# Attention head-pair loop re-pipelined across PE, ACT and DVE: value products delayed by one pair, second stick-breaking weight buffer, MoBA transpose bank moved

A Trainium2 kernel in raw Bass, reviewed for correctness before it was run.

## The reference

~~~python
import math
import jax, jax.numpy as jnp
from jax import lax
import numpy as np
D_MODEL = 1024
BATCH = 1
SEQ = 256
DEPTH = 1
HEAD_DIM = 64
MOBA_HEADS = 8
SB_HEADS = 8
MOBA_WIDTH = MOBA_HEADS * HEAD_DIM
SB_WIDTH = SB_HEADS * HEAD_DIM
MOBA_BLOCK = 256
MOBA_TOPK = 3
MOBA_Q_CHUNK = 16
SB_Q_BLOCK = 128
MEM_TOKENS = 256
X_HEADS = 4
X_HEAD_DIM = 128
X_WIDTH = X_HEADS * X_HEAD_DIM
D_FF = 4 * D_MODEL
IN_COLS = 3 * MOBA_WIDTH + 3 * SB_WIDTH + 2 * D_MODEL
RMS_EPS = 1e-6
NEG = -1e30
kernel_name = "hybrid_moba_stickbreak_gated_block"
def rmsnorm(x, g):
    x32 = x.astype(jnp.float32)
    y = x32 * lax.rsqrt(jnp.mean(x32 * x32, axis=-1, keepdims=True) + RMS_EPS)
    return (y * g.astype(jnp.float32)).astype(x.dtype)
def split_heads(t, n):
    B, S, _ = t.shape
    return t.reshape(B, S, n, -1).transpose(0, 2, 1, 3)
def merge_heads(t):
    B, H, S, dh = t.shape
    return t.transpose(0, 2, 1, 3).reshape(B, S, H * dh)
def alibi_slopes(n_heads):
    return jnp.asarray([2.0 ** (-8.0 * (h + 1) / n_heads) for h in range(n_heads)], dtype=jnp.float32)
def moba_attention(q, k, v):
    B, H, S, dh = q.shape
    scale = dh ** -0.5
    nb = -(-S // MOBA_BLOCK)
    pad = nb * MOBA_BLOCK - S
    kp = jnp.pad(k, ((0, 0), (0, 0), (0, pad), (0, 0)))
    vp = jnp.pad(v, ((0, 0), (0, 0), (0, pad), (0, 0)))
    kb = kp.reshape(B, H, nb, MOBA_BLOCK, dh)
    vb = vp.reshape(B, H, nb, MOBA_BLOCK, dh)
    k_mean = jnp.mean(kb.astype(jnp.float32), axis=3)
    slopes = alibi_slopes(H)
    topk = min(MOBA_TOPK, nb)
    nc = S // MOBA_Q_CHUNK
    q_chunks = q.reshape(B, H, nc, MOBA_Q_CHUNK, dh).transpose(2, 0, 1, 3, 4)
    bi = jnp.arange(B)[:, None, None, None]
    hi = jnp.arange(H)[None, :, None, None]
    blk_ar = jnp.arange(MOBA_BLOCK)
    def chunk(args):
        c, qx = args
        start = c * MOBA_Q_CHUNK
        t = (start + jnp.arange(MOBA_Q_CHUNK)).astype(jnp.int32)
        blk = start // MOBA_BLOCK
        qx32 = qx.astype(jnp.float32)
        gate = jnp.einsum('bhqd,bhnd->bhqn', qx32, k_mean)
        gate = jnp.where(jnp.arange(nb) < blk, gate, NEG)
        _, idx = lax.top_k(gate, topk)
        valid = idx < blk
        k_sel = kb[bi, hi, idx]
        v_sel = vb[bi, hi, idx]
        s_sel = jnp.einsum('bhqd,bhqnkd->bhqnk', qx, k_sel).astype(jnp.float32) * scale
        k_pos = idx[..., None] * MOBA_BLOCK + blk_ar
        dist = (t[None, None, :, None, None] - k_pos).astype(jnp.float32)
        s_sel = s_sel - slopes[None, :, None, None, None] * dist
        s_sel = jnp.where(valid[..., None], s_sel, NEG).reshape(B, H, MOBA_Q_CHUNK, topk * MOBA_BLOCK)
        k_own = lax.dynamic_slice_in_dim(kp, blk * MOBA_BLOCK, MOBA_BLOCK, axis=2)
        v_own = lax.dynamic_slice_in_dim(vp, blk * MOBA_BLOCK, MOBA_BLOCK, axis=2)
        own_pos = blk * MOBA_BLOCK + blk_ar
        d_own = (t[:, None] - own_pos[None, :]).astype(jnp.float32)
        s_own = jnp.einsum('bhqd,bhkd->bhqk', qx, k_own).astype(jnp.float32) * scale
        s_own = s_own - slopes[None, :, None, None] * d_own
        s_own = jnp.where(own_pos[None, :] <= t[:, None], s_own, NEG)
        p = jax.nn.softmax(jnp.concatenate([s_sel, s_own], axis=-1), axis=-1)
        p_sel = p[..., :topk * MOBA_BLOCK].reshape(B, H, MOBA_Q_CHUNK, topk, MOBA_BLOCK).astype(v.dtype)
        p_own = p[..., topk * MOBA_BLOCK:].astype(v.dtype)
        return (jnp.einsum('bhqnk,bhqnkd->bhqd', p_sel, v_sel)
                + jnp.einsum('bhqk,bhkd->bhqd', p_own, v_own))
    out = lax.map(chunk, (jnp.arange(nc, dtype=jnp.int32), q_chunks))
    return out.transpose(1, 2, 0, 3, 4).reshape(B, H, S, dh)
def stick_breaking_attention(q, k, v):
    B, H, S, dh = q.shape
    scale = dh ** -0.5
    outs = []
    for start in range(0, S, SB_Q_BLOCK):
        end = start + SB_Q_BLOCK
        qx = q[:, :, start:end]
        kx = k[:, :, :end]
        vx = v[:, :, :end]
        z = jnp.einsum('bhqd,bhkd->bhqk', qx, kx).astype(jnp.float32) * scale
        t = start + jnp.arange(SB_Q_BLOCK)
        s = jnp.arange(end)
        causal = s[None, :] < t[:, None]
        sp = jnp.where(causal, jax.nn.softplus(z), 0.0)
        log_rest = lax.cumsum(sp, axis=3, reverse=True) - sp
        a = jnp.where(causal, jnp.exp(jax.nn.log_sigmoid(z) - log_rest), 0.0)
        outs.append(jnp.einsum('bhqk,bhkd->bhqd', a.astype(v.dtype), vx))
    return jnp.concatenate(outs, axis=2)
def cross_attention(h, mem_n, w_q, w_kv, w_o):
    q = split_heads(h @ w_q, X_HEADS)
    kv = mem_n @ w_kv
    k = split_heads(kv[..., :X_WIDTH], X_HEADS)
    v = split_heads(kv[..., X_WIDTH:], X_HEADS)
    s = jnp.einsum('bhqd,bhkd->bhqk', q, k).astype(jnp.float32) * (X_HEAD_DIM ** -0.5)
    p = jax.nn.softmax(s, axis=-1).astype(v.dtype)
    return merge_heads(jnp.einsum('bhqk,bhkd->bhqd', p, v)) @ w_o
def setup_inputs(seed: int = 0) -> dict:
    key = jax.random.key(seed)
    ks = jax.random.split(key, 20)
    def w(k, shape, fan_in):
        return jax.random.normal(k, shape, jnp.float32) * (fan_in ** -0.5)
    def gain(k, shape):
        return 1.0 + 0.02 * jax.random.normal(k, shape, jnp.float32)
    L = DEPTH
    return {
        "x": jax.random.normal(ks[0], (BATCH, SEQ, D_MODEL), jnp.float32),
        "mem": jax.random.normal(ks[1], (BATCH, MEM_TOKENS, D_MODEL), jnp.float32),
        "g_mix": gain(ks[2], (L, D_MODEL)),
        "w_in": w(ks[3], (L, D_MODEL, IN_COLS), D_MODEL),
        "w_br_moba": w(ks[4], (L, MOBA_WIDTH, D_MODEL), MOBA_WIDTH),
        "w_br_sb": w(ks[5], (L, SB_WIDTH, D_MODEL), SB_WIDTH),
        "w_out": w(ks[6], (L, D_MODEL, D_MODEL), D_MODEL),
        "g_cross": gain(ks[7], (L, D_MODEL)),
        "g_mem": gain(ks[8], (L, D_MODEL)),
        "w_xq": w(ks[9], (L, D_MODEL, X_WIDTH), D_MODEL),
        "w_xkv": w(ks[10], (L, D_MODEL, 2 * X_WIDTH), D_MODEL),
        "w_xo": w(ks[11], (L, X_WIDTH, D_MODEL), X_WIDTH),
        "g_mlp": gain(ks[12], (L, D_MODEL)),
        "w_up": w(ks[13], (L, D_MODEL, D_FF), D_MODEL),
        "w_down": w(ks[14], (L, D_FF, D_MODEL), D_FF),
        "g_final": gain(ks[15], (D_MODEL,)),
    }
def reference(x, mem, g_mix, w_in, w_br_moba, w_br_sb, w_out, g_cross, g_mem,
              w_xq, w_xkv, w_xo, g_mlp, w_up, w_down, g_final):
    o1 = 3 * MOBA_WIDTH
    o2 = o1 + 3 * SB_WIDTH
    o3 = o2 + D_MODEL
    for l in range(DEPTH):
        h = rmsnorm(x, g_mix[l])
        proj = h @ w_in[l]
        qa = split_heads(proj[..., 0:MOBA_WIDTH], MOBA_HEADS)
        ka = split_heads(proj[..., MOBA_WIDTH:2 * MOBA_WIDTH], MOBA_HEADS)
        va = split_heads(proj[..., 2 * MOBA_WIDTH:o1], MOBA_HEADS)
        qb = split_heads(proj[..., o1:o1 + SB_WIDTH], SB_HEADS)
        kbh = split_heads(proj[..., o1 + SB_WIDTH:o1 + 2 * SB_WIDTH], SB_HEADS)
        vbh = split_heads(proj[..., o1 + 2 * SB_WIDTH:o2], SB_HEADS)
        gate_a = jax.nn.sigmoid(proj[..., o2:o3])
        gate_b = jax.nn.sigmoid(proj[..., o3:])
        y_a = merge_heads(moba_attention(qa, ka, va)) @ w_br_moba[l]
        y_b = merge_heads(stick_breaking_attention(qb, kbh, vbh)) @ w_br_sb[l]
        x = x + (gate_a * y_a + gate_b * y_b) @ w_out[l]
        x = x + cross_attention(rmsnorm(x, g_cross[l]), rmsnorm(mem, g_mem[l]),
                                w_xq[l], w_xkv[l], w_xo[l])
        u = rmsnorm(x, g_mlp[l]) @ w_up[l]
        x = x + jnp.square(jax.nn.relu(u)) @ w_down[l]
    return rmsnorm(x, g_final)
_drawn_inputs = setup_inputs
def setup_inputs(seed=0):
    import zlib
    import numpy as np
    out = dict(_drawn_inputs(seed))
    spreads = {}
    factors = {'g_mix': 5.273, 'g_cross': 8.0, 'g_mem': 8.0, 'g_mlp': 9.989, 'g_final': 8.056}
    for name, (base, spread) in spreads.items():
        noise = np.random.default_rng([zlib.crc32(name.encode()), seed]).standard_normal(out[name].shape)
        drawn = base * np.exp(spread * noise) if base else spread * noise
        out[name] = __import__('jax').numpy.asarray(drawn.astype(out[name].dtype))
    for name, factor in factors.items():
        out[name] = (out[name] * factor).astype(out[name].dtype)
    return out
~~~

## The kernel before

This version passed the check below.

Parts that the change does not touch are left out, as marked.

~~~python
import concourse.bass as bass
from concourse import mybir
from contextlib import ExitStack
P = 128
def weight_chunks(width, xw, d, ff):
    qkv, at = 3 * width, {}
    cols = [("w_in", 0, 8, base + 256 * j, 256) for base in (0, qkv) for j in range(4)]
    cols += [("w_in", 4 * j, 4, base, 512) for base in (2 * width, qkv + 2 * width) for j in range(2)]
    at["gate"] = len(cols)
    cols += [("w_in", 0, 8, 2 * qkv + 256 * j, 256) for j in range(2 * d // 256)]
    mem_k = [("w_xkv", 0, 8, 256 * j, 256) for j in range(2)]
    mem_v = [("w_xkv", 4 * j, 4, xw, 512) for j in range(2)]
    at["mem_k0"] = len(cols)
    cols += [mem_k[0]]
    at["branch"] = len(cols)
    cols += [(w, 0, 4, 512 * n, 512) for n in range(2) for w in ("w_br_moba", "w_br_sb")]
    at["out"] = len(cols)
    cols += [("w_out", 2 * j, 2, 0, 1024) for j in range(4)]
    at["mem_k1"], at["mem_v0"], at["xq"], at["mem_v1"] = (len(cols) + j for j in (0, 1, 2, 4))
    cols += [mem_k[1], mem_v[0]] + [("w_xq", 0, 8, 256 * j, 256) for j in range(2)] + [mem_v[1]]
    at["xo"] = len(cols)
    cols += [("w_xo", 2 * j, 2, 0, 1024) for j in range(2)]
# ... lines 23 to 31 left out
def hybrid_layer(nc, x, head0, head, chunk1, chunk2, mem, memT, g_final, weights, ff, out):
    fp32, f32r = mybir.dt.float32, mybir.dt.float32r
    ACT, ALU = mybir.ActivationFunctionType, mybir.AluOpType
    AX = mybir.AxisListType.X
    SEQ, D = x.shape[1], x.shape[2]
    TOK = SEQ // P
    KT = D // P
    HEADS, DH = 8, 64
    WIDTH = HEADS * DH
    XH, XDH = 4, 128
    XW = XH * XDH
    RING, RAW = 4, 6
    CH = 2048
    PAIRS = ff // (2 * P)
    EPS, NEG = 1e-6, -1e30
# ... lines 47 to 49 left out
    MK = [at_chunk["mem_k0"], at_chunk["mem_k1"]]
    MV = [at_chunk["mem_v0"], at_chunk["mem_v1"]]
    LAST = len(chunks) - 1
    BODY = 12
    PER = BODY // 2
    ITERS = (PAIRS - 4) // PER
# ... lines 56 to 66 left out
    H = 512
    GAINS = 32
    PIECES = [(0, k, k + 1) for k in range(KT)] + [(1, k, k + 2) for k in range(0, 8, 2)] + [(2, 0, 4), (2, 4, 8)]
# ... lines 70 to 72 left out
    with ctx:
        at = [(nc.sbuf_base + 31) // 32 * 32]
        def place(name, shape, dt=fp32, over=None):
            size = 4
            for s in shape[1:]:
                size *= s
            offset = at[0] if over is None else over
            t = nc.alloc_sbuf_tensor_at(name, shape, dt, offset=offset)
            if over is None:
                at[0] += (size + 31) // 32 * 32
            return t, offset
        def sb(name, shape, dt=fp32, over=None):
            return place(name, shape, dt, over)[0]
        def skip_to(place_in_512):
            at[0] += (place_in_512 - at[0]) % 512
        def by_tokens(name, step, place_in_512):
            skip_to(place_in_512)
            return place(name, [P, KT, SEQ + step // 4], f32r)
        def sem(name):
            return ctx.enter_context(nc.semaphore(name))
# ... lines 93 to 108 left out
        qkT, o = place("qkT", [P, 16, SEQ])
        zeros = sb("zeros", [P, P], over=o)
        mixT_hi = sb("mixT_hi", [P, KT, SEQ], f32r, over=o)
        mixT_lo = sb("mixT_lo", [P, KT, SEQ], f32r, over=o + 8192)
        xqT = sb("xqT", [P, XH, SEQ], over=o)
        t_sum = sb("t_sum", [P, 2, 4 * 512], over=o)
        t_lo = sb("t_lo", [P, 2, 4 * 512], f32r, over=o)
        v_tok, o = place("v_tok", [P, TOK, 2 * WIDTH])
        mkT = sb("mkT", [P, XH, SEQ], over=o)
        mv_tok = sb("mv_tok", [P, TOK, XW], over=o + 4096)
        gfin = sb("gfin", [P, D], over=o)
        gateT, o = place("gateT", [P, 16, SEQ])
        xs = sb("xs", [P, TOK, D], over=o)
        memT_raw = sb("memT_raw", [P, KT, SEQ], over=o)
        mem_tok = sb("mem_tok", [P, TOK, D], over=o + 8192)
        o = at[0]
        aT_hi_all, _ = by_tokens("aT_hi", 0, 192)
        aT_hi = aT_hi_all[:, :, 0:SEQ]
        aT_lo_all, _ = by_tokens("aT_lo", 0, 320)
        aT_lo = aT_lo_all[:, :, 0:SEQ]
        skip_to(128)
        f_hi = sb("f_hi", [P, 2, 8 * P], f32r, over=o)
        f_lo = sb("f_lo", [P, 2, 8 * P], f32r, over=o + 8192)
        alibi, o = place("alibi", [P, HEADS, SEQ])
        mo_u = sb("mo_u", [P, 2, 384])
        mo_pT = sb("mo_pT", [P, 2, 384])
        sb_aT = sb("sb_aT", [P, 2, 384])
        sb_t, o_t = place("sb_t", [P, 2, 384])
        sp_hi = sb("sp_hi", [P, 2, 384], f32r, over=o_t)
        sb_sp, o_sp = place("sb_sp", [P, 2, 384])
        sp_lo = sb("sp_lo", [P, 2, 384], f32r, over=o_sp)
# ... lines 140 to 150 left out
        HEAD = KT * 2 * SEQ
        head_all = sb("head_all", [P, HEAD + GAINS], over=o - 4 * HEAD)
        gT = head_all[:, HEAD:HEAD + GAINS]
        def head_tile(k):
            return head_all[:, 2 * SEQ * (KT - 1 - k):2 * SEQ * (KT - k)]
        ident = sb("ident", [P, P])
        neg_ones_r = sb("neg_ones_r", [P, P], f32r)
# ... lines 158 to 170 left out
        mo_nmax = sb("mo_nmax", [P, 4])
        mo_sum = sb("mo_sum", [P, 4])
        mo_rsum = sb("mo_rsum", [P, 4])
        x3_ms = sb("x3_ms", [P, TOK, 2])
        x3_part = sb("x3_part", [P, TOK])
        x_scale = sb("x_scale", [P, 2])
        x_max = sb("x_max", [P, XH, 2])
        x_bias = sb("x_bias", [P, XH, 2])
        x_sum = sb("x_sum", [P, XH, 2])
        x_rsum = sb("x_rsum", [P, XH, 2])
        assert at[0] <= nc.sbuf_usable_end
        X, MEM, X1, X2, X3 = range(5)
        G_MIX, G_CROSS, G_MEM, G_MLP = range(0, 32, 8)
        banks = ctx.enter_context(nc.psum_tensor("bank", [P, 8, 512], fp32))
        bank = [banks[:, i, :] for i in range(8)]
        MO_S, MO_PT, SB_Z, ATT_O = (2, 3), (6, 3), (4, 5), 7
        WARM_UP = 8
        V_BANKS, MV_BANKS, X_S, X_PT = ((0, 1), (6, 7)), (5, 2), (0, 1, 3, 6), (7, 4, 3, 6)
        X_ROW_BANK, MEM_ROW_BANK = 7, 1
        P3, P4, P5, P2, P1, P6, P7 = 1, 2, 3, 5, 4, 6, 7
        X3_BANKS = (P4, P5, P2, P3)
        def UP_BANK(u):
            return 1 if u == 1 else 0
        x_in = [sem(f"x_in{t}") for t in range(TOK)]
        raw_in = [sem(f"raw_in{s}") for s in range(RAW)]
        head_arrived = [sem(f"head_arrived{k}") for k in range(KT - 1)] + [raw_in[0]]
        piece_in = [sem(f"piece_in{i}") for i in range(len(PIECES))]
        piece_hi, piece_lo = sem("piece_hi"), sem("piece_lo")
        diag_ready, row_done, row_ready = sem("diag_ready"), sem("row_done"), sem("row_ready")
        memT_in, mem_in, gfin_in = sem("memT_in"), sem("mem_in"), sem("gfin_in")
        stored = sem("stored")
        ident_ready, masks_ready, alibi_ready = sem("ident_ready"), sem("masks_ready"), sem("alibi_ready")
        zeros_ready = sem("zeros_ready")
        pool_step, dve_step = sem("pool_step"), sem("dve_step")
        w_hi_ready, w_lo_ready, w_used = sem("w_hi_ready"), sem("w_lo_ready"), sem("w_used")
        half_ready, sumsq_act, sumsq_dve = sem("half_ready"), sem("sumsq_act"), sem("sumsq_dve")
        rstd_ready = sem("rstd_ready")
        NAMES = {X: "x", MEM: "mem", X1: "x1", X2: "x2"}
        transposed = {n: sem(f"{NAMES[n]}_transposed") for n in (X1, X2)}
        hi_done = {n: sem(f"{s}_hi_done") for n, s in NAMES.items()}
        lo_done = {n: sem(f"{s}_lo_done") for n, s in NAMES.items()}
        qk_evac, v_evac, gate_evac = sem("qk_evac"), sem("v_evac"), sem("gate_evac")
        mo_s, mo_biased, mo_exp, mo_normed = sem("mo_s"), sem("mo_biased"), sem("mo_exp"), sem("mo_normed")
        mo_t, mo_pt = sem("mo_t"), sem("mo_pt")
        sb_z, sb_abs, sb_e, sb_ln = sem("sb_z"), sem("sb_abs"), sem("sb_e"), sem("sb_ln")
        sb_raw, sp_hi_done, sp_lo_done, sb_c = sem("sb_raw"), sem("sp_hi_done"), sem("sp_lo_done"), sem("sb_c")
        sb_exp, sb_av = sem("sb_exp"), sem("sb_av")
        att_hi, att_lo = sem("att_hi"), sem("att_lo")
        sig_ready = sem("sig_ready")
        mixed, mix_hi, mix_lo = sem("mixed"), sem("mix_hi"), sem("mix_lo")
# ... lines 221 to 234 left out
        def _(sp):
# ... lines 236 to 240 left out
            def load_piece(i):
                c, k0, k1 = PIECES[i]
                cols = slice(k0 * 256, k1 * 256)
                src = (chunk1, chunk2)[c - 1][k0 // (k1 - k0)]
                sp.dma_start(raw[:, c, cols], src).then_inc(raw_in[c] if k1 == KT else piece_in[i], 16)
            sp.dma_start(head_all[:, HEAD - 2 * SEQ:HEAD + GAINS], head0).then_inc(head_arrived[0], 16)
            for k in range(1, KT):
# ... lines 248 to 253 left out
            for c in range(4, LOOP0):
# ... lines 255 to 257 left out
                if c == 9:
                    sp.wait_ge(sumsq_act, 1)
                    sp.wait_ge(sumsq_dve, 1)
                    sp.dma_start(memT_raw[:, :, :], memT[:, :, :]).then_inc(memT_in, 16)
            with sp.Fori(0, ITERS) as i:
# ... lines 263 to 274 left out
        def _(pool):
# ... lines 276 to 289 left out
            pool.wait_ge(sumsq_act, 1)
            pool.wait_ge(sumsq_dve, 1)
            rsqrt(X)
            step(nc.gpsimd.memset(neg_ones, -1.0))
# ... lines 294 to 300 left out
            step(nc.gpsimd.iota(alibi[:, 0, :], pattern=[[1, SEQ]], base=-P, channel_multiplier=-1,
                                allow_small_or_imprecise_dtypes=True))
            for h in range(HEADS - 1, -1, -1):
                step(nc.gpsimd.tensor_scalar(alibi[:, h, :], alibi[:, 0, :], 2.0 ** (-8.0 * (h + 1) / HEADS), 0.0,
                                             ALU.mult, ALU.add))
            for h in range(HEADS):
                last = nc.gpsimd.affine_select(out=alibi[:, h, :], in_=alibi[:, h, :], compare_op=ALU.is_ge, fill=NEG,
                                               base=P, pattern=[[-1, SEQ]], channel_multiplier=1)
                last.then_inc(alibi_ready, 1)
            pool.wait_ge(sumsq_dve, 2)
            rsqrt(MEM)
            pool.wait_ge(sumsq_dve, 3)
            rsqrt(X1)
            for t in range(TOK):
                pool.wait_ge(sumsq_act, 2 * t + 2)
                nc.gpsimd.tensor_scalar(x3_part[:, t:t + 1], x3_ms[:, t, 0:1], EPS, 0.0, ALU.add, ALU.add)\
                    .then_inc(x3_parted, 1)
                pool.wait_ge(x3_mean, t + 1)
                nc.gpsimd.tensor_tensor(rstd[:, X3, t:t + 1], var[:, X3, t:t + 1], half[:, 0:1], ALU.pow)\
                    .then_inc(rstd_ready, 1)
        T_AT = {X1: [(b, m) for b in (0, 1, 6, 7) for m in range(2)],
                X2: [(0, 0), (1, 0), (7, 0), (4, 0), (2, 0), (2, 1), (3, 0), (3, 1)]}
        def t_tile(n, k):
            b, m = T_AT[n][k]
            return bank[b][:, SEQ * m:SEQ * m + SEQ]
        def bank_full(n, k):
            return 1 + max(j for j in range(KT) if T_AT[n][j][0] == T_AT[n][k][0])
        def flat(t):
            return t.rearrange("p b t -> p (b t)")
        @block.scalar
        def _(act):
            copy = nc.scalar.activation
            nc.scalar.preload_act_table_set("natural_log_exp_and_others")
            def split_hi(slot, rslot, arrived, used):
                act.wait_ge(raw_in[rslot], arrived)
                if used is not None:
                    act.wait_ge(w_used, used)
                copy(w_hi[:, slot, :], raw[:, rslot, :], ACT.Copy).then_inc(w_hi_ready, 1)
            def split(c):
                split_hi(c % RING, c % RAW, 16 * (c // RAW + 1), c - RING + 1 if c >= RING else None)
            def high_T(n, k, dst, g):
                act.wait_ge(transposed[n], bank_full(n, k))
                copy(dst[:, k, :], t_tile(n, k), ACT.Copy, scale=gT[:, g + k:g + k + 1]).then_inc(hi_done[n], 1)
            def high_in(n, k, dst, whole, g):
                copy(dst[:, k, :], whole[:, k, :], ACT.Copy, scale=gT[:, g + k:g + k + 1])\
                    .then_inc(hi_done[n], 1)
            def split_piece(i):
                c, k0, k1 = PIECES[i]
                cols = slice(k0 * 256, k1 * 256)
                act.wait_ge(raw_in[c] if k1 == KT else piece_in[i], 16)
                copy(w_hi[:, c, cols], raw[:, c, cols], ACT.Copy)\
                    .then_inc(w_hi_ready if k1 == KT else piece_hi, 1)
            for k in range(KT):
                act.wait_ge(head_arrived[k], 16)
                copy(hT_hi[:, k, :], head_tile(k)[:, 0:SEQ], ACT.Copy, scale=gT[:, G_MIX + k:G_MIX + k + 1])\
                    .then_inc(hi_done[X], 1)
                copy(w_hi[:, 0, k * SEQ:k * SEQ + SEQ], head_tile(k)[:, SEQ:2 * SEQ], ACT.Copy)\
                    .then_inc(w_hi_ready if k == KT - 1 else piece_hi, 1)
            for i in range(KT, len(PIECES)):
                split_piece(i)
# ... lines 361 to 366 left out
            def v_out(b):
                act.wait_ge(w_used, 10 + 2 * b)
                for t in range(TOK):
                    copy(v_tok[:, t, b * WIDTH:(b + 1) * WIDTH], bank[V_BANKS[b][t]][:, :], ACT.Copy,
                         scale=rstd[:, X, t:t + 1]).then_inc(v_evac, 1)
            def att_high(p):
                act.wait_ge(sb_av, p + 1)
                copy(aT_hi[:, p:p + 5:4, :], bank[ATT_O].rearrange("p (b q) -> p b q", b=2), ACT.Copy)\
                    .then_inc(att_hi, 1)
            def softplus_exp(p):
                act.wait_ge(sb_z, p + 1)
                if p:
                    act.wait_ge(sb_c, p)
                copy(sb_t[:, :, :], banks[:, SB_Z[0]:SB_Z[1] + 1, 0:384], ACT.Abs).then_inc(sb_abs, 1)
                act.wait_ge(sb_abs, p + 1)
                copy(sb_t[:, :, :], sb_t[:, :, :], ACT.Exp, scale=-1.0).then_inc(sb_e, 1)
                act.wait_ge(sb_e, p + 1)
                copy(sb_t[:, :, :], sb_t[:, :, :], ACT.Ln, bias=1.0).then_inc(sb_ln, 1)
                act.wait_ge(mo_biased, p + 1)
                for i in range(2):
                    for q, (a, b) in enumerate(((0, 128), (128, 384))):
                        last = copy(mo_u[:, i, a:b], mo_u[:, i, a:b], ACT.Exp,
                                    bias=mo_nmax[:, 2 * i + q:2 * i + q + 1],
                                    accum_out=mo_sum[:, 2 * i + q:2 * i + q + 1])
                last.then_inc(mo_exp, 1)
                act.wait_ge(sb_raw, p + 1)
                copy(sp_hi[:, :, :], sb_sp[:, :, :], ACT.Copy).then_inc(sp_hi_done, 1)
            act.wait_ge(memT_in, 16)
            split(12)
            softplus_exp(0)
            v_out(0)
            split(13)
            for k in range(KT):
                high_in(MEM, k, mT_hi, memT_raw, G_MEM)
                if k == KT // 2:
                    split(14)
            v_out(1)
            split(15)
            for p in range(HEADS // 2):
                act.wait_ge(sb_c, p + 1)
                if p:
                    act.wait_ge(sb_av, p)
                copy(sb_aT[:, :, :], banks[:, SB_Z[0]:SB_Z[1] + 1, 0:384], ACT.Exp).then_inc(sb_exp, 1)
                split(GATE0 + 2 * p + 4)
                if p + 1 < HEADS // 2:
                    softplus_exp(p + 1)
                att_high(p)
                split(GATE0 + 2 * p + 5)
            act.wait_ge(gate_evac, 8)
            for n in range(2):
                for b in range(2):
                    s = gateT[:, 8 * b + 4 * n:8 * b + 4 * n + 4, :]
                    copy(s, s, ACT.Sigmoid).then_inc(sig_ready, 1)
                if n == 0:
                    split(24)
            for j in range(4):
                act.wait_ge(mixed, j + 1)
                copy(flat(mixT_hi[:, 2 * j:2 * j + 2, :]), gated_a[:, j % 2, :], ACT.Copy).then_inc(mix_hi, 1)
                if j == 1:
                    split(25)
                    split(26)
                if j == 2:
                    split(27)
            for c in range(28, 31):
# ... lines 431 to 442 left out
            for h in range(XH):
                act.wait_ge(x_biased, h + 1)
                for t in range(TOK):
                    last = copy(x_p[:, h, SEQ * t:SEQ * t + SEQ], bank[X_S[h]][:, SEQ * t:SEQ * t + SEQ], ACT.Exp,
                                bias=x_bias[:, h, t:t + 1], scale=x_scale[:, t:t + 1],
                                accum_out=x_sum[:, h, t:t + 1])
# ... lines 449 to 539 left out
        def _(dve):
# ... lines 541 to 548 left out
            def split_lo(slot, rslot, hi):
                dve.wait_ge(w_hi_ready, hi)
                low(w_lo[:, rslot, :], raw[:, rslot, :], w_hi[:, slot, :]).then_inc(w_lo_ready, 1)
            def split(c):
                split_lo(c % RING, c % RAW, c + 1)
# ... lines 554 to 564 left out
            def split_piece(i):
                c, k0, k1 = PIECES[i]
                cols = slice(k0 * 256, k1 * 256)
                dve.wait_ge(*((w_hi_ready, c + 1) if k1 == KT else (piece_hi, piece_no(i))))
                low(w_lo[:, c, cols], raw[:, c, cols], w_hi[:, c, cols])\
                    .then_inc(w_lo_ready if k1 == KT else piece_lo, 1)
            def diagonal(n, rows):
                dve.wait_ge(rstd_ready, rows)
# ... lines 573 to 576 left out
            def spread(dst, b, rows):
                dve.wait_ge(row_done, rows)
                nc.vector.tensor_copy(dst[:, :], bank[b][:, 0:SEQ]).then_inc(row_ready, 1)
            def halves_of(t):
                return t.rearrange("p (a n) -> p a n", a=2)
# ... lines 582 to 584 left out
            for k in range(KT):
                dve.wait_ge(head_arrived[k], 16)
                dve.wait_ge(hi_done[X], k + 1)
                nc.vector.scalar_tensor_tensor(hT_lo[:, k, :], head_tile(k)[:, 0:SEQ],
                                               gT[:, G_MIX + k:G_MIX + k + 1], hT_hi[:, k, :].bitcast(fp32),
                                               ALU.mult, sub).then_inc(lo_done[X], 1)
                dve.wait_ge(*((w_hi_ready, 1) if k == KT - 1 else (piece_hi, k + 1)))
                low(w_lo[:, 0, k * SEQ:k * SEQ + SEQ], head_tile(k)[:, SEQ:2 * SEQ], w_hi[:, 0, k * SEQ:k * SEQ + SEQ])\
                    .then_inc(w_lo_ready if k == KT - 1 else piece_lo, 1)
            for i in range(KT, len(PIECES)):
                split_piece(i)
            split(3)
            dve.wait_ge(x_in[1], 16)
            sum_squares(xs[:, 1, :], res[:, 1, :], X, 1).then_inc(sumsq_dve, 1)
            dve.wait_ge(ident_ready, 1)
            diagonal(X, 1)
            split(4)
            spread(rstd_row, X_ROW_BANK, 1)
            dve.wait_ge(row_ready, 1)
            for c in range(8):
                dve.wait_ge(w_used, c + 1)
                nc.vector.scalar_tensor_tensor(qkT[:, 2 * c:2 * c + 2, :], halves_of(bank[c][:, :]),
                                               DH ** -0.5 if c % 4 < 2 else 1.0, twice(rstd_row[:, :]),
                                               ALU.mult, ALU.mult).then_inc(qk_evac, 1)
                split(c + 5)
            dve.wait_ge(mem_in, 16)
            for t in range(TOK):
                last = sum_squares(mem_tok[:, t, :], mem_tok[:, t, :], MEM, t)
            last.then_inc(sumsq_dve, 1)
            def att_low(p):
                dve.wait_ge(att_hi, p + 1)
                low(aT_lo[:, p:p + 5:4, :], bank[ATT_O].rearrange("p (b q) -> p b q", b=2), aT_hi[:, p:p + 5:4, :])\
                    .then_inc(att_lo, 1)
            def scores(p):
                dve.wait_ge(mo_s, p + 1)
                if p:
                    dve.wait_ge(mo_t, p)
                for i in range(2):
                    for q, (a, b, c) in enumerate(((0, 128, 128), (128, 384, 0))):
                        last = nc.vector.tensor_tensor_reduce(out=mo_u[:, i, a:b], in0=bank[MO_S[i]][:, a:b],
                                                              in1=alibi[:, 2 * p + i, c:SEQ], scale=1.0, scalar=-3e38,
                                                              op0=ALU.add, op1=ALU.max,
# ... lines 627 to 629 left out
                dve.wait_ge(sb_ln, p + 1)
                nc.vector.scalar_tensor_tensor(sb_sp[:, :, :], banks[:, SB_Z[0]:SB_Z[1] + 1, 0:384], 0.0, sb_t[:, :, :],
                                               ALU.max, ALU.add).then_inc(sb_raw, 1)
                dve.wait_ge(mo_exp, p + 1)
                step(nc.vector.reciprocal(mo_rsum[:, :], mo_sum[:, :]))
                for i in range(2):
                    for q, (a, b) in enumerate(((0, 128), (128, 384))):
                        last = nc.vector.tensor_scalar(mo_u[:, i, a:b], mo_u[:, i, a:b],
                                                       mo_rsum[:, 2 * i + q:2 * i + q + 1], None, ALU.mult)
                last.then_inc(mo_normed, 1)
                dve.wait_ge(sp_hi_done, p + 1)
                low(sp_lo[:, :, :], sb_sp[:, :, :], sp_hi[:, :, :]).then_inc(sp_lo_done, 1)
            dve.wait_ge(alibi_ready, HEADS)
            scores(0)
            diagonal(MEM, 2)
            split(13)
            for k in range(KT):
                low_in(MEM, k, mT_hi, mT_lo, memT_raw, G_MEM)
                if k == KT // 2:
                    split(14)
            split(15)
            spread(mem_row, MEM_ROW_BANK, 2)
            def gate_out(h):
                dve.wait_ge(w_used, GATE0 + h + 1)
                nc.vector.tensor_tensor(gateT[:, 2 * h:2 * h + 2, :], halves_of(bank[h % 2][:, :]),
                                        twice(rstd_row[:, :]), ALU.mult).then_inc(gate_evac, 1)
            dve.wait_ge(lo_done[MEM], KT)
            for p in range(HEADS // 2):
                gate_out(2 * p)
                dve.wait_ge(mo_t, p + 1)
                if p:
                    dve.wait_ge(sb_av, p)
                for i in range(2):
                    last = nc.vector.tensor_copy(mo_pT[:, i, :], bank[MO_PT[i]][:, 0:384])
                last.then_inc(mo_pt, 1)
                split(GATE0 + 2 * p + 4)
                if p + 1 < HEADS // 2:
                    scores(p + 1)
                gate_out(2 * p + 1)
                att_low(p)
                split(GATE0 + 2 * p + 5)
            split(24)
            def mem_k_out(i, b):
                dve.wait_ge(row_ready, 2)
                dve.wait_ge(w_used, MK[i] + 1)
                nc.vector.tensor_tensor(mkT[:, 2 * i:2 * i + 2, :], halves_of(bank[b][:, :]), twice(mem_row[:, :]),
                                        ALU.mult).then_inc(mk_evac, 1)
            mem_k_out(0, 3)
            for j in range(4):
                n, jj = j // 2, j % 2
                dve.wait_ge(w_used, BR0 + 2 * n + 1)
                dve.wait_ge(sig_ready, 2 * n + 1)
                if j >= 2:
                    dve.wait_ge(mix_hi, j - 1)
                nc.vector.tensor_tensor(gated_a[:, jj, :], bank[4 * n + jj][:, :], flat(gateT[:, 2 * j:2 * j + 2, :]),
                                        ALU.mult)
                dve.wait_ge(w_used, BR0 + 2 * n + 2)
# ... lines 687 to 699 left out
            def wait_tile(t, c, n, used):
                i = 2 * t + c
                dve.wait_ge(*((tile_done, 3 * n + i + 1) if i < 3 else (w_used, used)))
            def add_residual(n, used, banks, done):
                for t in range(TOK):
                    for c in range(2):
                        wait_tile(t, c, n, used)
                        s = res[:, t, 512 * c:512 * c + 512]
                        last = nc.vector.tensor_tensor(s, bank[banks[2 * t + c]][:, :], s, ALU.add)
                    last.then_inc(done, 1)
            add_residual(0, OUT0 + 4, (0, 1, 2, 3), x1_ready)
# ... lines 711 to 716 left out
            for t in range(TOK):
                last = sum_squares(xs[:, t, :], res[:, t, :], X1, t)
            last.then_inc(sumsq_dve, 1)
            split(33)
            dve.wait_ge(rstd_ready, 3)
# ... lines 722 to 890 left out
        def _(pe):
            mm, tr = nc.tensor.matmul, nc.tensor.transpose
            def weights_T(c, xh, xl, k0, nk, outs, used, kt_wait=None, between=None):
                cols = CH // nk
                if used is not None:
                    pe.wait_ge(w_lo_ready, used)
                order = [(k, m) for m in range(len(outs)) for k in range(nk)]
                if kt_wait:
# ... lines 899 to 911 left out
            def weights_move(chunk, xh, xl, k0, nk, outs, used, start, stop, tiles=False, between=None):
                cols = CH // nk
                wh, wl = w_hi[:, chunk % RING, :], w_lo[:, chunk % RAW, :]
                pe.wait_ge(w_lo_ready, used)
                for t in range(TOK):
                    for cs in ([[0], [1]] if tiles else [range(cols // 512)]):
                        for k in range(nk):
                            if between and (t, k) == (0, 1):
                                between()
                            sh, sl = xh[:, k0 + k, t * P:(t + 1) * P], xl[:, k0 + k, t * P:(t + 1) * P]
                            for n, (s, w) in enumerate(((sh, wh), (sh, wl), (sl, wh))):
                                for c in cs:
                                    last = mm(outs[t][c], s, w[:, k * cols + 512 * c:k * cols + 512 * c + 512],
# ... lines 925 to 928 left out
            def halves(b):
                return [bank[b][:, 0:SEQ], bank[b][:, SEQ:2 * SEQ]]
            def transpose_stream(n, src, ready):
                for t in range(TOK):
# ... lines 933 to 940 left out
            def pieces_of(c):
                def wait(k):
                    if c == 0:
                        pe.wait_ge(lo_done[X], k + 1)
                    for i, (chunk, k0, k1) in enumerate(PIECES):
                        if (chunk, k0) == (c, k):
                            pe.wait_ge(*((w_lo_ready, c + 1) if k1 == KT else (piece_lo, piece_no(i))))
                return wait
            def spread_rstd(b, n):
                pe.wait_ge(masks_ready, 1)
                pe.wait_ge(diag_ready, n)
                mm(bank[b][:, 0:SEQ], neg_ones, rstd_diag[:, :], start=True, stop=True).then_inc(row_done, 1)
            for c in range(8):
                if c == X_ROW_BANK:
                    pe.wait_ge(row_ready, 1)
                weights_T(c, hT_hi, hT_lo, 0, KT, halves(c), c + 1 if c > 2 else None,
                          pieces_of(c) if c <= 2 else None,
                          (lambda: spread_rstd(X_ROW_BANK, 1)) if c == 3 else None)
            def scores(p):
                if p:
                    pe.wait_ge(mo_pt, p)
                    pe.wait_ge(sb_exp, p)
                heads = [(i, slice(DH * i, DH * i + DH)) for i in range(2)]
                for i, r in heads:
                    q, k = qkT[r, p, :], qkT[r, 4 + p, :]
                    mm(bank[MO_S[i]][:, 0:128], q[:, 0:P], k[:, 0:P], start=True, stop=True)
                for i, r in heads:
                    q, k = qkT[r, p, :], qkT[r, 4 + p, :]
                    last = mm(bank[MO_S[i]][:, 128:384], q[:, P:SEQ], k, start=True, stop=True)
                last.then_inc(mo_s, 1)
                for i, r in heads:
                    q, k = qkT[r, 8 + p, :], qkT[r, 12 + p, :]
                    mm(bank[SB_Z[i]][:, 0:256], k[:, 0:P], q, start=True, stop=False, skip_group_check=True)
                for i, r in heads:
                    q, k = qkT[r, 8 + p, :], qkT[r, 12 + p, :]
                    mm(bank[SB_Z[i]][:, 256:384], k[:, P:SEQ], q[:, P:SEQ], start=False, stop=False,
                       skip_group_check=True)
                if p == 0:
                    pe.wait_ge(masks_ready, 2)
                for i in range(2):
                    last = mm(bank[SB_Z[i]][:, 0:384].rearrange("p (b q) -> p b q", b=3)[:, 0:3:2, :], ident_r[:, :],
                              future_r[:, :, :], start=False, stop=False, skip_group_check=True)
                last.then_inc(sb_z, 1)
            for c in range(8, 12):
# ... lines 985 to 988 left out
                             j == 0, j == 1)
                if c == 9:
                    pe.wait_ge(qk_evac, 8)
                    scores(0)
            def gate(h, m):
                c = GATE0 + h
                for kk in range(KT):
                    a = kk * 256 + m * P
                    wh, wl = w_hi[:, c % RING, a:a + P], w_lo[:, c % RAW, a:a + P]
                    for n, (w, v) in enumerate(((wh, hT_hi), (wh, hT_lo), (wl, hT_hi))):
                        last = mm(halves(h % 2)[m], w, v[:, kk, :], start=kk == 0 and n == 0,
                                  stop=kk == KT - 1 and n == 2)
                return last
            def attended(p):
                o = bank[ATT_O]
                for b, a_ in enumerate((mo_pT, sb_aT)):
                    if b == 1:
                        pe.wait_ge(sb_exp, p + 1)
                    for kt, (qa, qb, ka, kb) in enumerate(((0, 256, 0, 256), (128, 256, 256, 384))):
                        for i in range(2):
                            v0 = b * WIDTH + DH * (2 * p + i)
                            last = mm(o[DH * i:DH * i + DH, SEQ * b + qa:SEQ * b + qb], v_tok[:, kt, v0:v0 + DH],
                                      a_[:, i, ka:kb], start=b == 0 and kt == 0, stop=kt == 1, skip_group_check=True)
                last.then_inc(sb_av, 1)
            for p in range(HEADS // 2):
                if p == 0:
                    pe.wait_ge(v_evac, 2)
                    spread_rstd(MEM_ROW_BANK, 2)
                else:
                    pe.wait_ge(gate_evac, 2 * p - 1)
                pe.wait_ge(w_lo_ready, GATE0 + 2 * p + 1)
                gate(2 * p, 0)
                gate(2 * p, 1).then_inc(w_used, 1)
                pe.wait_ge(sp_lo_done, p + 1)
                for i in range(2):
                    z = bank[SB_Z[i]]
                    for sp in (sp_hi, sp_lo):
                        mm(z[:, 128:256], neg_ones_r[:, :], sp[:, i, 256:384], start=False, stop=False,
                           skip_group_check=True)
                    mm(z[:, 0:384], neg_tri_r[:, :], sp_hi[:, i, :], start=False, stop=False, skip_group_check=True)
                    last = mm(z[:, 0:384], neg_tri_r[:, :], sp_lo[:, i, :], start=False, stop=True,
                              skip_group_check=True)
                last.then_inc(sb_c, 1)
                pe.wait_ge(mo_normed, p + 1)
                if p == 0:
                    pe.wait_ge(v_evac, 4)
                for i in range(2):
                    for j in range(3):
                        t = tr(bank[MO_PT[i]][:, P * j:P * j + P], mo_u[:, i, P * j:P * j + P], ident[:, :])
                t.then_inc(mo_t, 1)
                pe.wait_ge(*((gate_evac, 2 * p) if p else (row_ready, 2)))
                pe.wait_ge(w_lo_ready, GATE0 + 2 * p + 2)
                gate(2 * p + 1, 0)
                if p + 1 < HEADS // 2:
                    scores(p + 1)
                gate(2 * p + 1, 1).then_inc(w_used, 1)
                pe.wait_ge(mo_pt, p + 1)
                if p:
                    pe.wait_ge(att_lo, p)
                attended(p)
            pe.wait_ge(lo_done[MEM], KT)
            weights_T(MK[0], mT_hi, mT_lo, 0, KT, halves(3), MK[0] + 1)
            pe.wait_ge(gate_evac, 8)
            pe.wait_ge(att_lo, 4)
            for n in range(2):
                for b in range(2):
                    c = BR0 + 2 * n + b
                    o = 4 * n + 2 * b
                    if c == BR0 + 1:
                        pe.wait_ge(mk_evac, 1)
                    if c == BR0 + 2:
                        pe.wait_ge(sb_exp, HEADS // 2)
                    weights_T(c, aT_hi, aT_lo, 4 * b, 4, halves(o) + halves(o + 1), c + 1)
            for j in range(4):
                c = OUT0 + j
# ... lines 1064 to 1130 left out
            def down_plain(u):
# ... lines 1132 to 1135 left out
                for p, pairs in ((P4, ((A21, B11), (A22, B21))), (P5, ((A21, B12), (A22, B22))),
                                 (P2, ((A11, B11), (A12, B21))), (P3, ((D1, B12), (D2, B22)))):
                    for k, (a, n) in enumerate(pairs):
                        sh, sl = f_hi[:, b, a * P:a * P + P], f_lo[:, b, a * P:a * P + P]
                        for j, (s, w) in enumerate(((sh, wh), (sh, wl), (sl, wh))):
                            last = mm(bank[p], s, w[:, n * H:n * H + H], start=False, stop=(k, j) == (1, 2),
                                      skip_group_check=True)
                    last.then_inc(w_used if p == P3 else tile_done, 1)
            up(0, kt_wait=lambda k: pe.wait_ge(lo_done[X2], k + 1))
            up(1)
# ... lines 1146 to 1154 left out
def kernel(**inputs):
# ... lines 1156 to 1175 left out
    for name, a in laid_out.items():
        a = np.ascontiguousarray(a)
        arrays[f"in_{name}_dram"] = a
        args.append(nc.dram_tensor(f"in_{name}_dram", a.shape, mybir.dt.from_np(a.dtype), kind="ExternalInput").ap())
    shape = inputs["x"].shape
    out = nc.dram_tensor("out_dram", shape, mybir.dt.float32, kind="ExternalOutput").ap()
# ... lines 1182 to 1184 left out
~~~

## The change

The change takes the attention-times-value matmuls of a head pair off the critical path by running them in the next pair's trip, after half of that trip's odd gate projection. The second transposed-probability tile moves from bank 3 to bank 0, so the next pair's scores no longer wait for DVE to copy it out. Pair 1's stick-breaking weights get their own buffer in the idle tail of `gateT`, so ACT can write them while pair 0's are still unread. The high/low evacuations on ACT and DVE shift by one pair to match.

~~~diff
--- before.py
+++ after.py
@@ -120,8 +120,9 @@
         gateT, o = place("gateT", [P, 16, SEQ])
         xs = sb("xs", [P, TOK, D], over=o)
         memT_raw = sb("memT_raw", [P, KT, SEQ], over=o)
         mem_tok = sb("mem_tok", [P, TOK, D], over=o + 8192)
+        sb_aT1 = sb("sb_aT1", [P, 2, 384], over=o + 12288)
         o = at[0]
         aT_hi_all, _ = by_tokens("aT_hi", 0, 192)
         aT_hi = aT_hi_all[:, :, 0:SEQ]
         aT_lo_all, _ = by_tokens("aT_lo", 0, 320)
@@ -182,9 +183,9 @@
         X, MEM, X1, X2, X3 = range(5)
         G_MIX, G_CROSS, G_MEM, G_MLP = range(0, 32, 8)
         banks = ctx.enter_context(nc.psum_tensor("bank", [P, 8, 512], fp32))
         bank = [banks[:, i, :] for i in range(8)]
-        MO_S, MO_PT, SB_Z, ATT_O = (2, 3), (6, 3), (4, 5), 7
+        MO_S, MO_PT, SB_Z, ATT_O = (2, 3), (6, 0), (4, 5), 7
         WARM_UP = 8
         V_BANKS, MV_BANKS, X_S, X_PT = ((0, 1), (6, 7)), (5, 2), (0, 1, 3, 6), (7, 4, 3, 6)
         X_ROW_BANK, MEM_ROW_BANK = 7, 1
         P3, P4, P5, P2, P1, P6, P7 = 1, 2, 3, 5, 4, 6, 7
@@ -326,8 +327,10 @@
         def bank_full(n, k):
             return 1 + max(j for j in range(KT) if T_AT[n][j][0] == T_AT[n][k][0])
         def flat(t):
             return t.rearrange("p b t -> p (b t)")
+        def sb_weights(p):
+            return sb_aT1 if p == 1 else sb_aT
         @block.scalar
         def _(act):
             copy = nc.scalar.activation
             nc.scalar.preload_act_table_set("natural_log_exp_and_others")
@@ -403,16 +406,20 @@
             v_out(1)
             split(15)
             for p in range(HEADS // 2):
                 act.wait_ge(sb_c, p + 1)
+                if p == 1:
+                    act.wait_ge(sumsq_dve, 2)
+                if p >= 2:
+                    act.wait_ge(sb_av, 2 * p - 3)
+                copy(sb_weights(p)[:, :, :], banks[:, SB_Z[0]:SB_Z[1] + 1, 0:384], ACT.Exp).then_inc(sb_exp, 1)
+                split(GATE0 + 2 * p + 4)
                 if p:
-                    act.wait_ge(sb_av, p)
-                copy(sb_aT[:, :, :], banks[:, SB_Z[0]:SB_Z[1] + 1, 0:384], ACT.Exp).then_inc(sb_exp, 1)
-                split(GATE0 + 2 * p + 4)
+                    att_high(p - 1)
                 if p + 1 < HEADS // 2:
                     softplus_exp(p + 1)
-                att_high(p)
                 split(GATE0 + 2 * p + 5)
+            att_high(HEADS // 2 - 1)
             act.wait_ge(gate_evac, 8)
             for n in range(2):
                 for b in range(2):
                     s = gateT[:, 8 * b + 4 * n:8 * b + 4 * n + 4, :]
@@ -654,21 +661,25 @@
                 nc.vector.tensor_tensor(gateT[:, 2 * h:2 * h + 2, :], halves_of(bank[h % 2][:, :]),
                                         twice(rstd_row[:, :]), ALU.mult).then_inc(gate_evac, 1)
             dve.wait_ge(lo_done[MEM], KT)
             for p in range(HEADS // 2):
+                if p == HEADS // 2 - 1:
+                    dve.wait_ge(sb_av, 2)
                 gate_out(2 * p)
+                split(GATE0 + 2 * p + 4)
+                if p:
+                    att_low(p - 1)
                 dve.wait_ge(mo_t, p + 1)
                 if p:
                     dve.wait_ge(sb_av, p)
                 for i in range(2):
                     last = nc.vector.tensor_copy(mo_pT[:, i, :], bank[MO_PT[i]][:, 0:384])
                 last.then_inc(mo_pt, 1)
-                split(GATE0 + 2 * p + 4)
                 if p + 1 < HEADS // 2:
                     scores(p + 1)
                 gate_out(2 * p + 1)
-                att_low(p)
                 split(GATE0 + 2 * p + 5)
+            att_low(HEADS // 2 - 1)
             split(24)
             def mem_k_out(i, b):
                 dve.wait_ge(row_ready, 2)
                 dve.wait_ge(w_used, MK[i] + 1)
@@ -957,9 +968,9 @@
                           pieces_of(c) if c <= 2 else None,
                           (lambda: spread_rstd(X_ROW_BANK, 1)) if c == 3 else None)
             def scores(p):
                 if p:
-                    pe.wait_ge(mo_pt, p)
+                    pe.wait_ge(mo_normed, p)
                     pe.wait_ge(sb_exp, p)
                 heads = [(i, slice(DH * i, DH * i + DH)) for i in range(2)]
                 for i, r in heads:
                     q, k = qkT[r, p, :], qkT[r, 4 + p, :]
@@ -1000,18 +1011,25 @@
                                   stop=kk == KT - 1 and n == 2)
                 return last
             def attended(p):
                 o = bank[ATT_O]
-                for b, a_ in enumerate((mo_pT, sb_aT)):
+                for b, a_ in enumerate((mo_pT, sb_weights(p))):
                     if b == 1:
                         pe.wait_ge(sb_exp, p + 1)
                     for kt, (qa, qb, ka, kb) in enumerate(((0, 256, 0, 256), (128, 256, 256, 384))):
                         for i in range(2):
                             v0 = b * WIDTH + DH * (2 * p + i)
                             last = mm(o[DH * i:DH * i + DH, SEQ * b + qa:SEQ * b + qb], v_tok[:, kt, v0:v0 + DH],
                                       a_[:, i, ka:kb], start=b == 0 and kt == 0, stop=kt == 1, skip_group_check=True)
                 last.then_inc(sb_av, 1)
+            def attend(p):
+                pe.wait_ge(mo_pt, p + 1)
+                if p:
+                    pe.wait_ge(att_lo, p)
+                attended(p)
             for p in range(HEADS // 2):
+                if p:
+                    pe.wait_ge(mo_pt, p)
                 if p == 0:
                     pe.wait_ge(v_evac, 2)
                     spread_rstd(MEM_ROW_BANK, 2)
                 else:
@@ -1028,25 +1046,25 @@
                     mm(z[:, 0:384], neg_tri_r[:, :], sp_hi[:, i, :], start=False, stop=False, skip_group_check=True)
                     last = mm(z[:, 0:384], neg_tri_r[:, :], sp_lo[:, i, :], start=False, stop=True,
                               skip_group_check=True)
                 last.then_inc(sb_c, 1)
+                pe.wait_ge(*((gate_evac, 2 * p) if p else (row_ready, 2)))
+                pe.wait_ge(w_lo_ready, GATE0 + 2 * p + 2)
+                gate(2 * p + 1, 0)
+                if p:
+                    attend(p - 1)
                 pe.wait_ge(mo_normed, p + 1)
+                pe.wait_ge(gate_evac, 2 * p + 1)
                 if p == 0:
                     pe.wait_ge(v_evac, 4)
                 for i in range(2):
                     for j in range(3):
                         t = tr(bank[MO_PT[i]][:, P * j:P * j + P], mo_u[:, i, P * j:P * j + P], ident[:, :])
                 t.then_inc(mo_t, 1)
-                pe.wait_ge(*((gate_evac, 2 * p) if p else (row_ready, 2)))
-                pe.wait_ge(w_lo_ready, GATE0 + 2 * p + 2)
-                gate(2 * p + 1, 0)
                 if p + 1 < HEADS // 2:
                     scores(p + 1)
                 gate(2 * p + 1, 1).then_inc(w_used, 1)
-                pe.wait_ge(mo_pt, p + 1)
-                if p:
-                    pe.wait_ge(att_lo, p)
-                attended(p)
+            attend(HEADS // 2 - 1)
             pe.wait_ge(lo_done[MEM], KT)
             weights_T(MK[0], mT_hi, mT_lo, 0, KT, halves(3), MK[0] + 1)
             pe.wait_ge(gate_evac, 8)
             pe.wait_ge(att_lo, 4)
~~~

## The check

The check is the build for the chip, then a run in the instruction-level simulator with its race detector on. The run must end, and the outputs must be finite and agree with the reference within bounds. The ways it can end:

A. it passes
B. a data race: two accesses to the same memory (SBUF, PSUM or DRAM) that nothing orders, a PSUM bank conflict among them
C. a semaphore race: a wait that different increments can meet, or an increment or clear that is not ordered with a wait and can change what the wait sees
D. deadlock or hang: instructions wait on each other for ever, whether the build finds the cycle, the simulator stops, or the run times out
E. NaN or inf turns up in an output or on the way
F. wrong values: finite, but they differ from the reference by more than the check allows
G. a read of memory that was never written or still holds another tile's data, or an access out of bounds
H. the build refuses the kernel: no space, an operand or instruction that the hardware rules do not allow, or a check of the builder such as low-precision accumulation
I. the chip stops the program with an error

## The review, before the run

**Bank 0 (least trusted).** It now holds even gates and `MO_PT[1]`.
- Per trip, PE writes `gate(2p)` and DVE reads it in `gate_out(2p)`, raising `gate_evac` to 2p+1.
- PE waits `pe.wait_ge(gate_evac, 2 * p + 1)` before the transposes. DVE copies after `mo_t` p+1 and raises `mo_pt`.
- The next even gate is behind the new `if p: pe.wait_ge(mo_pt, p)` at the top of the trip.
- After the loop, `attend(3)` waits `mo_pt` 4 before BR0 writes banks 0 and 1.
- Every PE write and DVE read is ordered both ways. This matters because the Trainium skill's PSUM page makes any two engines in one bank and quadrant a collision.

**Other banks.**
- Banks 2 and 3 hold only scores here. DVE's reads precede `mo_normed`, which `scores(p)` now waits on. MK[0] later writes bank 3, after PE has seen `mo_normed` 4.
- Banks 4 and 5: ACT's Exp read is covered by `sb_exp`, and DVE's read comes before `sp_lo_done`.
- Bank 6: the next transposes follow `mo_pt` p. For p=0, `v_evac` 4 is still waited.
- Bank 7: `sb_av`, then `att_hi`, then `att_lo`, and `attend(p)` waits `att_lo` p.
- Bank 1: `row_ready` 2 for p=0, then `gate_evac` 2p.

**`sb_aT1`.** It spans `o+12288` to `o+15360`.
- It lies over `mem_tok[:, 1, 0:768]`. DVE's last MEM sum of squares raises `sumsq_dve` to 2, and ACT waits for that at p=1.
- It also lies over `gateT` rows 12 to 14, written by `gate_out(6)` and `gate_out(7)`. DVE waits `sb_av` 2 first, which is `attended(1)` done.
- `xs` and `memT_raw` end at `o+8192` and do not touch it.

**`sb_aT`.** It is written at p=0, 2 and 3. `sb_av, 2 * p - 3` gives 1 and 3, exactly the completions of `attended(0)` and `attended(2)`. `sb_weights(p)` selects the same buffer on ACT and PE.

**`mo_pT` and `mo_u`.** DVE overwrites `mo_pT` for p only after `sb_av` p, so the delayed `attend(p-1)` has read it. `mo_u` is rewritten after `mo_t`.

**Deadlock trace.**
- p=0: PE does `gate(0)`, `sb_c` 1 and `gate(1,0)`. `gate_evac` 1 comes from DVE's first loop action. `scores(1)` needs `sb_exp` 1, which needs only `sb_c` 1.
- p=1: `attend(0)` needs `mo_pt` 1 and `sb_exp` 1. `att_high(0)`, then `att_low(0)`, then `mo_pt` 2 follow. PE's transposes and `scores(2)` need neither `att_lo` nor `mo_pt` 2.
- p=2: `attend(1)` needs `att_lo` 1, already issued. ACT's Exp needs `sb_c` 3 and, of `sb_av`, only 1.
- p=3: `gate(7,0)` needs chunk 19 (`w_lo_ready` 20), split in trip 1. `attend(2)` raises `sb_av` to 3. That frees ACT's Exp, `split(22)`, `att_high(2)`, DVE's `att_low(2)` and `mo_pt` 4, then `attend(3)`.
- DVE's `sb_av` 2 before `gate_out(6)` is already met by its p=2 wait.
- Tail: DVE runs `att_low(3)` before `split(24)`, so PE's `att_lo` 4 does not depend on the later chunk. No cycle appears.

**Weight rings.** The split order stays 16, 17, …, 23 on both engines. ACT reuses a `w_hi` slot only after `w_used` c−3. `w_used` is still raised by the second half of each odd gate, so splitting that gate around other work is safe. `w_lo` has six slots and is covered through `w_hi_ready`.

**Semaphores.** Each changed counter has a single incrementing engine and rises in program order. Totals stay at 4 for `sb_av`, `att_hi`, `att_lo` and `mo_pt`, and 8 for `gate_evac`.

**Accumulation.** Each gate half opens with `start=True`, so transposes left in bank 0 cannot leak into it. The odd gate's first half is closed before other banks are used.

**Late overlays.** `mkT` lies over `v_tok`, but `mem_k_out` waits for MK[0], which PE issues after `attend(3)`.

**Numerics and build.** Dtypes, shapes and operations are unchanged. `sb_aT1` is fully written before use, aligned like `gateT`, and adds no SBUF.

The remaining doubt lies in the omitted lines, which might use one of these regions.

A 91%, B 4%, C 1%, D 2%, E 0.5%, F 1%, G 0.3%, H 0.1%, I 0.1%.

Forecast: A

## The result

The version passed the check.

## An earlier try

An earlier version of this change failed with a data race:

~~~text
PsumBankConflict: PSUM bank conflict (core 0): PE WRITE(bank) and the earlier Activation READ(bank) both use PSUM bank 4, partitions 0-31, and nothing orders them: the earlier instruction is Activation instruction #57 and engine PE is only synchronized with Activation instructions through #56. Two engines may not access one 2048-byte PSUM bank within the same 32-partition quadrant at the same time, reads included and whether or not their bytes overlap (here partitions 0-127 on Activation and 0-127 on PE): the bank is one single-ported RAM per partition and the hardware does not arbitrate. On trn2 the NEFF runs to completion and NRT reports TRAINIUM_NC_ERROR_TYPE_PSUM_COLLISION (NRT_EXEC_COMPLETED_WITH_ERR, code 1004), a colliding read can return corrupted data and a colliding Activation or DVE write is mostly dropped; measured for every pairing of a PE write, an Activation read or write and a DVE read or write in one block, clean across quadrants and across banks. Order the two with a semaphore wait, or put them on different banks. (neuron-cc's scheduler fences such pairs, in a pass concourse does not run; Tile serializes the accesses to each PSUM bank.)
[cut]
~~~

From that version to this one:

~~~diff
--- before.py
+++ after.py
@@ -178,19 +178,19 @@
         x_max = sb("x_max", [P, XH, 2])
         x_bias = sb("x_bias", [P, XH, 2])
         x_sum = sb("x_sum", [P, XH, 2])
         x_rsum = sb("x_rsum", [P, XH, 2])
         assert at[0] <= nc.sbuf_usable_end
         X, MEM, X1, X2, X3 = range(5)
         G_MIX, G_CROSS, G_MEM, G_MLP = range(0, 32, 8)
         banks = ctx.enter_context(nc.psum_tensor("bank", [P, 8, 512], fp32))
         bank = [banks[:, i, :] for i in range(8)]
-        MO_S, MO_PT, SB_Z, ATT_O = (2, 3), 6, (4, 5), 7
+        MO_S, MO_PT, SB_Z, ATT_O = (2, 3), (6, 0), (4, 5), 7
         WARM_UP = 8
         V_BANKS, MV_BANKS, X_S, X_PT = ((0, 1), (6, 7)), (5, 2), (0, 1, 3, 6), (7, 4, 3, 6)
         X_ROW_BANK, MEM_ROW_BANK = 7, 1
         P3, P4, P5, P2, P1, P6, P7 = 1, 2, 3, 5, 4, 6, 7
         X3_BANKS = (P4, P5, P2, P3)
         def UP_BANK(u):
             return 1 if u == 1 else 0
         x_in = [sem(f"x_in{t}") for t in range(TOK)]
         raw_in = [sem(f"raw_in{s}") for s in range(RAW)]
@@ -322,23 +322,18 @@
         T_AT = {X1: [(b, m) for b in (0, 1, 6, 7) for m in range(2)],
                 X2: [(0, 0), (1, 0), (7, 0), (4, 0), (2, 0), (2, 1), (3, 0), (3, 1)]}
         def t_tile(n, k):
             b, m = T_AT[n][k]
             return bank[b][:, SEQ * m:SEQ * m + SEQ]
         def bank_full(n, k):
             return 1 + max(j for j in range(KT) if T_AT[n][j][0] == T_AT[n][k][0])
         def flat(t):
             return t.rearrange("p b t -> p (b t)")
-        def mo_pt_block(i, j):
-            return bank[MO_PT][:, P * j:P * j + P] if i == 0 else banks[:, MO_PT - 2 + j, 384:512]
-        def mo_pt_head(i):
-            return bank[MO_PT][:, 0:384].rearrange("p (j n) -> p j n", j=3) if i == 0 \
-                else banks[:, MO_PT - 2:MO_PT + 1, 384:512]
         def sb_weights(p):
             return sb_aT1 if p == 1 else sb_aT
         @block.scalar
         def _(act):
             copy = nc.scalar.activation
             nc.scalar.preload_act_table_set("natural_log_exp_and_others")
             def split_hi(slot, rslot, arrived, used):
                 act.wait_ge(raw_in[rslot], arrived)
                 if used is not None:
@@ -671,19 +666,19 @@
                     dve.wait_ge(sb_av, 2)
                 gate_out(2 * p)
                 split(GATE0 + 2 * p + 4)
                 if p:
                     att_low(p - 1)
                 dve.wait_ge(mo_t, p + 1)
                 if p:
                     dve.wait_ge(sb_av, p)
                 for i in range(2):
-                    last = nc.vector.tensor_copy(mo_pT[:, i, :].rearrange("p (j n) -> p j n", j=3), mo_pt_head(i))
+                    last = nc.vector.tensor_copy(mo_pT[:, i, :], bank[MO_PT[i]][:, 0:384])
                 last.then_inc(mo_pt, 1)
                 if p + 1 < HEADS // 2:
                     scores(p + 1)
                 gate_out(2 * p + 1)
                 split(GATE0 + 2 * p + 5)
             att_low(HEADS // 2 - 1)
             split(24)
             def mem_k_out(i, b):
                 dve.wait_ge(row_ready, 2)
@@ -1026,18 +1021,20 @@
                             last = mm(o[DH * i:DH * i + DH, SEQ * b + qa:SEQ * b + qb], v_tok[:, kt, v0:v0 + DH],
                                       a_[:, i, ka:kb], start=b == 0 and kt == 0, stop=kt == 1, skip_group_check=True)
                 last.then_inc(sb_av, 1)
             def attend(p):
                 pe.wait_ge(mo_pt, p + 1)
                 if p:
                     pe.wait_ge(att_lo, p)
                 attended(p)
             for p in range(HEADS // 2):
+                if p:
+                    pe.wait_ge(mo_pt, p)
                 if p == 0:
                     pe.wait_ge(v_evac, 2)
                     spread_rstd(MEM_ROW_BANK, 2)
                 else:
                     pe.wait_ge(gate_evac, 2 * p - 1)
                 pe.wait_ge(w_lo_ready, GATE0 + 2 * p + 1)
                 gate(2 * p, 0)
                 gate(2 * p, 1).then_inc(w_used, 1)
                 pe.wait_ge(sp_lo_done, p + 1)
@@ -1050,23 +1047,24 @@
                     last = mm(z[:, 0:384], neg_tri_r[:, :], sp_lo[:, i, :], start=False, stop=True,
                               skip_group_check=True)
                 last.then_inc(sb_c, 1)
                 pe.wait_ge(*((gate_evac, 2 * p) if p else (row_ready, 2)))
                 pe.wait_ge(w_lo_ready, GATE0 + 2 * p + 2)
                 gate(2 * p + 1, 0)
                 if p:
                     attend(p - 1)
                 pe.wait_ge(mo_normed, p + 1)
+                pe.wait_ge(gate_evac, 2 * p + 1)
                 if p == 0:
                     pe.wait_ge(v_evac, 4)
                 for i in range(2):
                     for j in range(3):
-                        t = tr(mo_pt_block(i, j), mo_u[:, i, P * j:P * j + P], ident[:, :])
+                        t = tr(bank[MO_PT[i]][:, P * j:P * j + P], mo_u[:, i, P * j:P * j + P], ident[:, :])
                 t.then_inc(mo_t, 1)
                 if p + 1 < HEADS // 2:
                     scores(p + 1)
                 gate(2 * p + 1, 1).then_inc(w_used, 1)
             attend(HEADS // 2 - 1)
             pe.wait_ge(lo_done[MEM], KT)
             weights_T(MK[0], mT_hi, mT_lo, 0, KT, halves(3), MK[0] + 1)
             pe.wait_ge(gate_evac, 8)
             pe.wait_ge(att_lo, 4)
~~~

## Which parts matter

Each of these was run through the same check:

- the change without its part at lines 1032 to 1048 (from `pe.wait_ge(mo_normed, p + 1)`) of the kernel before: failed with a data race ("PsumBankConflict: PSUM bank conflict (core 0): DVE READ(bank) and the earlier PE WRITE(bank) both use PSUM bank 0, partitions 0-31, and nothing orders them: the earlier instruction is PE instruction #562 and engine DVE is only synchronized with PE instructions through #548. Two engines may not access one 2048-byte PSUM bank within the same 32-partition quadrant at the same time, reads included and whether or not their bytes overlap (here partitions 0-127 on PE and 0-127 on DVE): the bank is one single-ported RAM per partition and the hardware does not ar")

## Why

The change passed. Two failed runs, an earlier try and this change with one part left out, show which orderings the riskiest bank choices depend on.

**Bank 0.** `MO_PT` is now `(6, 0)`, so bank 0 holds the even gates and also the second transposed tile. In trip p, PE writes `gate(2p)`, DVE reads it in `gate_out(2p)`, and PE then writes the transposes. `pe.wait_ge(gate_evac, 2 * p + 1)` orders that read before those writes.

- No other PE wait before the transposes covers the read. `mo_normed` p+1 is raised by DVE's `scores(p)`, which DVE runs before `gate_out(2p)`. `attend(p - 1)` waits on `mo_pt` p and `att_lo` p−1, both raised in earlier DVE trips.
- The run without the part from `pe.wait_ge(mo_normed, p + 1)` onward bears this out. It failed with a DVE read against an earlier PE write in bank 0.
- DVE's copy into `mo_pT`, its other read of bank 0 in the loop, waits for `mo_t`, so the reader in that report is taken to be `gate_out`.
- The report's distance fits as well. From #548 to #562 is 14 instructions: the eight cumulative-sum matmuls (four per head) plus six transposes, if only matmuls and transposes are numbered.
- The part left out also carries the reordering of the trip. The single wait was not run alone.

The reverse direction is `if p: pe.wait_ge(mo_pt, p)` at the top of the trip. `gate(2p)` must not write bank 0 while DVE still copies it. The next wait, `gate_evac` 2p−1, is raised before that copy and does not cover it. Removing this line alone was not run.

**Banks 4 and 5.** The earlier try put the second head's blocks in `banks[:, MO_PT - 2 + j, 384:512]` with `MO_PT` 6, so columns 384:512 of banks 4 to 6. It failed on bank 4, with a PE write after an unordered Activation read. By the code, that read is the Exp of `banks[:, SB_Z[0]:SB_Z[1] + 1, 0:384]`. ACT's other read of those banks, the Abs, is ordered through `sp_lo_done`. The columns were disjoint, but the bank was shared. In the passing version PE next writes banks 4 and 5 in `scores(p + 1)`, whose line `pe.wait_ge(sb_exp, p)`, taken on its own argument, waits for `sb_exp` p+1, the Exp of pair p.

**Banks 2 and 3.** With the transposes out of bank 3, only score tiles use these banks in the loop. DVE reads them before it raises `mo_normed`, so `pe.wait_ge(mo_normed, p)` in `scores` suffices. Weakening that wait while leaving `MO_PT[1]` at 3 would let new scores land during DVE's copy (not run).

**Bank 7.** `attend(p)` waits for `att_lo` p, which follows both evacuations of pair p−1.

**SBUF.** `sb_aT` is written at p = 0, 2 and 3. `sb_av, 2 * p - 3` gives 1 and 3, the ends of `attended(0)` and `attended(2)`. `sb_aT1` takes rows 12 to 14 of `gateT` and the start of `mem_tok[:, 1]`. ACT waits for `sumsq_dve` 2 before writing it. DVE has waited for `sb_av` 2 before `gate_out(6)`. That last wait repeats the one already made in DVE's p=2 trip, so the order does not hang on it alone.

**Progress.** `attend(p - 1)` stands before the transposes in PE's trip p. DVE's `mo_t` p+1 and `sb_av` p therefore both come from work PE reaches without `mo_pt` p+1.

The runs do not settle which waits are needed singly, how close any of them is, or whether the change is faster.

## On a chip

The pass says nothing of the speed that the new order is after, and no chip run is shown. The Trainium skill's page "PSUM — Partial Sum Buffer" says the hardware does not arbitrate a bank shared by two engines, so on a chip the result rests on the same semaphore waits in the code. That page also says colliding reads can be wrong near the edge of the overlap without the error being raised, so a clean status there would be weaker evidence than a matching output.

## The review in hindsight

The forecast was right. The deciding step was to name bank 0 as the least trusted place and close it both ways: "PE waits `pe.wait_ge(gate_evac, 2 * p + 1)` before the transposes" and "The next even gate is behind the new `if p: pe.wait_ge(mo_pt, p)`". The run without the part that holds the first of these waits failed in bank 0 with a DVE read and a PE write, the pair the review had named; no run left out the second alone.

It also closed banks 4 and 5, of which bank 4 is the one the earlier try failed on, with "ACT's Exp read is covered by `sb_exp`".

One thing stayed implicit. The review did not say why the neighbouring `mo_normed` wait fails to cover `gate_out(2p)`. DVE raises it one trip ahead (before the loop for p = 0), before that read. Saying so, and the like for PE's other waits before the transposes, would have shown that this handover needs the `gate_evac` wait.

## What to carry to other kernels

When a tile moves to another PSUM bank, list every reader and writer of the new bank over a whole trip, into the next trip, and before and after the loop, and find a wait for each handover in both directions. Free columns are not free space: the earlier try used disjoint columns of a bank that another engine was reading and failed as a bank conflict, as the Trainium skill's PSUM page would have it. For a nearby wait, check which trip the signalling engine raises it in; one raised before the read in question does not cover that read.
